# A change to a kernel

A Trainium2 kernel in Tile. Each change is traced through the code before it is run; then its result is given, and at the end why.

## The inputs

From the reference program:

~~~python
D_MODEL = 1024
BATCH = 1
SEQ = 1024
DEPTH = 1
DEC_BATCH = 8
DEC_SEQ = 1
PAST_LEN = 4096
PAGE_SIZE = 128
N_HEADS = 8
N_KV_HEADS = 2
HEAD_DIM = 64
ATTN_WIDTH = N_HEADS * HEAD_DIM
KV_WIDTH = N_KV_HEADS * HEAD_DIM
IDX_HEADS = 4
IDX_DIM = 64
TOPK_MAX = 256
Q_BLOCK = 128
GDN_HEADS = 4
GDN_DK = 128
GDN_DV = 128
GDN_KW = GDN_HEADS * GDN_DK
GDN_VW = GDN_HEADS * GDN_DV
CONV_W = 4
CONV_DIM = 2 * GDN_KW + GDN_VW
GDN_CHUNK = 64
MIX_WIDTH = ATTN_WIDTH + GDN_VW
MEM_LEN = 256
MEM_HEADS = 4
MEM_HEAD_DIM = 64
MEM_WIDTH = MEM_HEADS * MEM_HEAD_DIM
D_FF = -(-8 * D_MODEL // (3 * 256)) * 256
IN_SPLITS = (ATTN_WIDTH, KV_WIDTH, KV_WIDTH, IDX_HEADS * IDX_DIM, IDX_DIM, IDX_HEADS,
             GDN_KW, GDN_KW, GDN_VW, GDN_VW, GDN_HEADS, GDN_HEADS)
SPLIT_POINTS = tuple(int(s) for s in np.cumsum(IN_SPLITS)[:-1])
IN_WIDTH = int(sum(IN_SPLITS))
kernel_name = 'hybrid_dsa_gdn_decoder_step'
F32 = jnp.float32
~~~

The reference program's inputs, by name, type and shape:

~~~text
x_prompt: float32 [1, 1024, 1024]
x_sample: float32 [8, 1, 1024]
mem_prompt: float32 [1, 256, 1024]
cache_k: float32 [1, 320, 128, 2, 64]
cache_v: float32 [1, 320, 128, 2, 64]
cache_kidx: float32 [1, 320, 128, 64]
page_table: int32 [8, 32]
state_conv: float32 [1, 8, 3, 1536]
state_ssm: float32 [1, 8, 4, 128, 128]
cache_mem_k: float32 [1, 8, 256, 4, 64]
cache_mem_v: float32 [1, 8, 256, 4, 64]
attn_norm_g: float32 [1, 1024]
w_in: float32 [1, 1024, 3148]
q_norm_g: float32 [1, 64]
k_norm_g: float32 [1, 64]
conv_w: float32 [1, 4, 1536]
a_log: float32 [1, 4]
dt_bias: float32 [1, 4]
gdn_norm_g: float32 [1, 128]
w_out: float32 [1, 1024, 1024]
xattn_norm_g: float32 [1, 1024]
mem_norm_g: float32 [1, 1024]
w_mq: float32 [1, 1024, 256]
w_mk: float32 [1, 1024, 256]
w_mv: float32 [1, 1024, 256]
mq_norm_g: float32 [1, 64]
mk_norm_g: float32 [1, 64]
w_mo: float32 [1, 256, 1024]
ffn_norm_g: float32 [1, 1024]
w_gate: float32 [1, 1024, 2816]
w_up: float32 [1, 1024, 2816]
w_down: float32 [1, 2816, 1024]
~~~

## The kernel

This version passes the check below. Parts that the changes do not touch are left out, as marked.

~~~python
from itertools import chain, cycle
import concourse.bass as bass
import concourse.tile as tile
from concourse import mybir
F32 = mybir.dt.float32
FR = mybir.dt.float32r
BF = mybir.dt.bfloat16
I32 = mybir.dt.int32
U16 = mybir.dt.uint16
I16 = mybir.dt.int16
AF = mybir.ActivationFunctionType
OP = mybir.AluOpType
AX = mybir.AxisListType
PSUM = bass.MemoryType.PSUM
DRAM = bass.MemoryType.DRAM
D = 1024
T = 1024
NS = 8
NT = T + NS
KD = D // 128
GROUPS = ((0, 384), (384, 384), (768, 264))
GROUPS2 = ((0, 512), (512, 256), (768, 264))
HN = 512
UW = 1040
EPS = 1e-6
BIG = 1e30
C_QI, C_KI, C_GAB = 768, 1024, 3140
C_Q, C_K, C_V = 0, 512, 640
C_GQ, C_GK, C_GV, C_GZ = 1092, 1604, 2116, 2628
def f32(ap):
    return ap.bitcast(F32)
class Kernel:
    def __init__(self, tc, ins, outs):
        self.tc, self.nc, self.i, self.o = tc, tc.nc, ins, outs
        self.side, self.G = [], GROUPS
        self.set, self.set_users, self.bw = None, [], 512
    def mm(self, out, lhsT, rhs, start, stop):
        return self.nc.tensor.matmul(out, lhsT, rhs, start=start, stop=stop)
    def tr(self, out, in_, p):
        return self.nc.tensor.transpose(out, in_, self.ident[:p, :p])
    def unit(self, name, shape=None, dt=F32):
        return self.u.tile(shape or [128, UW], dt, name=name, tag="u")
    def ft(self, name, shape=None, dt=F32):
        return self.fp.tile(shape or [128, 388], dt, name=name, tag="f")
    def bt(self, name, shape=None):
        return self.hp.tile(shape or [128, self.bw], F32, name=name, tag="b", bufs=self.nB)
    def ht(self, name, shape=None, dt=F32):
        return self.hp.tile(shape or [128, 512], dt, name=name, tag="h")
    def bank(self, tag, name):
        if tag in ("ma", "mb"):
            return self.halves[:, 1 if tag == "mb" else 0]
        return self.ps.tile([128, 512], F32, name=name, tag=tag, bufs=self.nb[tag])
    def run(self, *threads):
        live = [[g, r, 0.0, u] for g, r, u in threads]
        while live:
# ... lines 56 to 66 left out
    def drain(self):
        for t in self.side:
            for _ in t[0]:
                pass
        self.side = []
    def table(self, ins, name):
        order = mybir.DependencyInfo(mybir.DependencyClass.NoSync, mybir.DependencyReason.DATA)
        dep = lambda a, b: self.tc.add_manual_dep(a.ins, b.ins.name, order, reason="activation tables")
        if name != self.set:
            pre = self.nc.scalar.preload_act_table_set(name)
            for u in self.set_users:
                dep(pre, u)
            self.set, self.set_pre, self.set_users = name, pre, []
        dep(ins, self.set_pre)
        self.set_users.append(ins)
    def exp(self, out, in_, **kw):
        self.table(self.nc.scalar.activation(out, in_, AF.Exp, **kw), "natural_log_exp_and_others")
    def ln(self, out, in_, **kw):
        self.table(self.nc.scalar.activation(out, in_, AF.Ln, **kw), "natural_log_exp_and_others")
    def silu(self, out, in_):
        self.table(self.nc.scalar.activation(out, in_, AF.Silu), "silu_and_others")
    def load_w(self, src, kt, n):
        raw = self.raw_w(kt, n)
        self.nc.sync.dma_start(raw, src.rearrange("(k p) c -> p k c", p=128))
        return self.split_w(raw)
    def raw_w(self, kt, n):
        return self.wp.tile([128, kt, n], F32, name="raw", tag="raw", bufs=2)
    def split_w(self, raw):
        shape = list(raw.shape)
        wh = self.wp.tile(shape, FR, name="wh", tag="wh", bufs=2)
        wl = self.wp.tile(shape, FR, name="wl", tag="wl", bufs=2)
        self.nc.scalar.copy(wh, raw)
        self.nc.gpsimd.tensor_sub(wl, raw, f32(wh))
        return wh, wl
    def proj(self, wh, wl, c0, m, g, ps, kt=KD, act=None, halo=0, close=True):
        g0, n = self.G[g]
        g0, n = g0 - halo, n + halo
        act = act or (lambda k: (self.AH[:, k, g0:g0 + n], self.AL[:, k, g0:g0 + n]))
        for k in range(kt):
            h, l = wh[:, k, c0:c0 + m], wl[:, k, c0:c0 + m]
            ah, al = act(k)
            self.mm(ps[:m, :n], h, ah, k == 0, False)
            self.mm(ps[:m, :n], h, al, False, False)
            self.mm(ps[:m, :n], l, ah, False, close and k == kt - 1)
    def split(self, src, h, l):
        self.nc.scalar.copy(h, src)
        self.nc.vector.tensor_sub(l, src, f32(h))
    def rstd(self, out, sums, scale):
        p = out.shape[0]
        self.ln(out, sums, bias=self.eps[:p], scale=scale)
        self.exp(out, out, scale=-0.5)
    def consts(self):
        nc, c = self.nc, self.c
        jp = c.tile([128, 128], I32, name="jp")
        nc.gpsimd.iota(jp, pattern=[[1, 128]], base=0, channel_multiplier=-1)
        self.ident = c.tile([128, 128], F32, name="ident")
        nc.vector.tensor_scalar(self.ident, jp, 0.0, None, op0=OP.is_equal)
        self.ones = c.tile([128, 128], F32, name="ones")
        nc.vector.memset(self.ones, 1.0)
        self.blk = c.tile([128, 128], F32, name="blk")
# ... lines 127 to 129 left out
        self.upper = c.tile([128, 128], F32, name="upper")
        nc.vector.tensor_scalar(self.upper, jp, 0.0, None, op0=OP.is_ge)
        self.eps = c.tile([128, 1], F32, name="eps")
        nc.vector.memset(self.eps, EPS)
        self.half = c.tile([128, 1], F32, name="half")
        nc.vector.memset(self.half, 0.5)
    def gains(self):
# ... lines 137 to 148 left out
        vc = c.tile([128, nrow], F32, name="vc")
# ... lines 150 to 154 left out
        self.alog = c.tile([128, 4], F32, name="alog")
        nc.sync.dma_start(self.alog, i["a_log"].to_broadcast([128, 4]))
        self.dtb = c.tile([128, 4], F32, name="dtb")
        nc.sync.dma_start(self.dtb, i["dt_bias"].to_broadcast([128, 4]))
    def norm_in(self, x, n, gb, dst, parts=2, banks=("sc", "sc"), eng=None):
        nc = self.nc
        xn = self.unit("xn", [128, D])
        ss = self.sm.tile([128, 2], F32, name="ss", tag="ss", bufs=3)
# ... lines 163 to 176 left out
        def load(t):
            n = 128 if t < 8 else NS
            x = self.unit("x", [128, D])
            nc.sync.dma_start(x[:n], self.i["x_prompt"][0, t * 128:(t + 1) * 128] if t < 8 else
                              self.i["x_sample"].rearrange("b o d -> (b o) d"))
            return x, n
# ... lines 183 to 193 left out
    def stage_ab(self):
        nc = self.nc
        w_in = self.i["w_in"][0]
        raw = self.raw_w(KD, 76)
        nc.sync.dma_start(raw[:, :, 0:68], w_in[:, C_KI:C_KI + 68].rearrange("(k p) c -> p k c", p=128))
        nc.sync.dma_start(raw[:, :, 68:76], w_in[:, C_GAB:C_GAB + 8].rearrange("(k p) c -> p k c", p=128))
        wh, wl = self.split_w(raw)
# ... lines 201 to 205 left out
        self.nat = self.k1.tile([128, 9, 76], F32, name="nat")
# ... lines 207 to 219 left out
        self.wi = self.k1.tile([128, 9, 4], F32, name="wi")
        nc.vector.tensor_scalar(self.wi, self.nat[:, :, 64:68], 0.5, None, op0=OP.mult)
    def stage_index_proj(self):
# ... lines 223 to 232 left out
        self.qi_s = self.k1.tile([128, 2, NS], F32, name="qi_s")
# ... lines 234 to 244 left out
    def stack(self, src, g0, n, qa, qb):
        nc = self.nc
        s = slice(g0, g0 + n)
        nc.scalar.copy(qa[0:64, s], src[0:64, :n])
        nc.vector.tensor_sub(qa[64:128, s], src[0:64, :n], f32(qa[0:64, s]))
        nc.scalar.copy(qb[64:128, s], src[64:128, :n])
        nc.vector.tensor_sub(qb[0:64, s], src[64:128, :n], f32(qb[64:128, s]))
    def stage_scores(self):
        nc = self.nc
        self.score, self.low = {}, {}
        for i in range(2, 8):
# ... lines 256 to 273 left out
            self.score[i] = self.scp.tile([128, nk], BF, name=f"score{i}")
            self.low[i] = self.lop.tile([128, nk], U16, name=f"low{i}")
            nc.scalar.copy(self.score[i], sc[:, :nk].bitcast(BF).rearrange("p (n two) -> p n two", two=2)[:, :, 1])
            nc.vector.tensor_copy(self.low[i], sc[:, :nk].bitcast(U16).rearrange("p (n two) -> p n two", two=2)[:, :, 0])
    def stage_topk(self):
        nc, K, V = self.nc, 256.0, self.nc.vector
        tl = list(range(2, 8))
        n, na = len(tl), len(tl) - 2
        t = lambda name, m=n: self.k1.tile([128, m], F32, name="tk_" + name)
        cnt, tmpc, pos, sg, ag, need, P, A, H, aim = (t(x) for x in ("cnt", "tmp", "pos", "sg", "ag", "need", "P", "A", "H", "aim"))
# ... lines 284 to 286 left out
        junk = lambda: self.tk.tile([128, 1024], BF, name="tkj", tag="junk")
        def on_dve(data, t, op, js):
            for j in js:
                i = tl[j]
                V.tensor_scalar(junk()[:, :(i + 1) * 128], data[i], t[:, j:j + 1], None, op0=op, op1=OP.add,
                                accum_out=cnt[:, j:j + 1])
                if j % 2:
                    yield
        def aims(need):
            V.tensor_copy(aim[:, :na], need[:, :na])
            for j in range(na, n):
                V.tensor_scalar(aim[:, j:j + 1], need[:, j:j + 1], 2.0, -128.0 * (tl[j] + 1), op0=OP.mult, op1=OP.add)
        def search(data, first, bits):
            V.memset(P, first + float(1 << (bits - 1)))
            for b in range(bits - 1, -1, -1):
                V.tensor_scalar(nb, P[:, na:], -1.0, 0.5, op0=OP.mult, op1=OP.add)
                for j in range(na, n):
                    nk = (tl[j] + 1) * 128
                    x = self.tk.tile([128, 1024], BF, name="tka", tag="sign")
# ... lines 306 to 312 left out
        for i in tl:
            nk = (i + 1) * 128
            w = self.tk.tile([128, 1024], BF, name="tkw", tag="w")[:, :nk]
# ... lines 316 to 324 left out
        V.tensor_scalar(pos, H, 0.0, None, op0=OP.is_ge)
# ... lines 326 to 329 left out
        for j, i in enumerate(tl):
            nk = (i + 1) * 128
            eq = self.tk.tile([128, 1024], BF, name="tkeq", tag="eq")
            V.tensor_scalar(eq[:, :nk], hi[i], H[:, j:j + 1], None, op0=OP.is_equal)
            w = self.tk.tile([128, 1024], U16, name="tkw", tag="w")
# ... lines 335 to 341 left out
        for j, i in enumerate(tl):
            nk = (i + 1) * 128
            w = self.tk.tile([128, 1024], U16, name="tkw", tag="w")[:, :nk]
            m = self.tk.tile([128, 1024], BF, name="tkm", tag="m")[:, :nk]
            eq = self.tk.tile([128, 1024], BF, name="tkeq", tag="eq")[:, :nk]
# ... lines 347 to 360 left out
    def head_norm(self, p, n, gain, out, sq, tag='mm'):
        nc = self.nc
        sq = sq[:, :n]
        nc.scalar.activation(sq, p[:, :n], AF.Square)
        p2 = self.bank(tag, "pss")
        self.mm(p2[:, :n], self.blk, sq, True, True)
        self.rstd(sq, p2[:, :n], 1.0 / 64)
        nc.vector.scalar_tensor_tensor(out, p[:, :n], gain, sq, op0=OP.mult, op1=OP.mult)
# ... lines 369 to 383 left out
    def stage_kvq(self):
        nc, V = self.nc, self.nc.vector
        w_in = self.i["w_in"][0]
        wh, wl = self.load_w(w_in[:, C_K:C_K + 128], KD, 128)
        nats = self.keep.tile([NS, 128], F32, name="knats")
# ... lines 389 to 394 left out
        wh, wl = self.load_w(w_in[:, C_V:C_V + 128], KD, 128)
        self.vnats = self.keep.tile([NS, 128], F32, name="vnats")
# ... lines 397 to 416 left out
    def stack_k(self, g):
        nc = self.nc
        h, l = (self.pp.tile([128, T], FR, name=f"k{x}{g}") for x in "hl")
# ... lines 420 to 429 left out
    def stack_q(self, i):
        nc = self.nc
        q = self.up.tile([128, 4, 128], F32, name="qld", tag="qld", bufs=1)
        nc.sync.dma_start(q, self.qscr[i // 3][:, :, 128 * (i % 3):128 * (i % 3) + 128].rearrange("t p q -> p t q"))
        qs = self.up.tile([128, 4, 2, 128], FR, name="qst", tag="qst", bufs=2)
        nc.scalar.copy(qs[0:64, :, 0], q[0:64])
        nc.vector.tensor_sub(qs[64:128, :, 0], q[0:64], f32(qs[0:64, :, 0]))
        nc.scalar.copy(qs[64:128, :, 1], q[64:128])
        nc.vector.tensor_sub(qs[0:64, :, 1], q[64:128], f32(qs[64:128, :, 1]))
        return qs
    def causal_bias(self):
        self.cbias = self.keep.tile([128, 256], F32, name="cbias")
        self.nc.vector.memset(self.cbias[:, 0:128], 0.0)
        self.nc.gpsimd.affine_select(self.cbias[:, 128:256], self.cbias[:, 0:128], pattern=[[-1, 128]], compare_op=OP.is_ge,
                                     fill=-BIG, base=0, channel_multiplier=1)
    def attend_logits(self, i, t, qs, P):
        nc, V = self.nc, self.nc.vector
        nk, g = (i + 1) * 128, t // 2
        bias = self.score[i] if i >= 2 else self.cbias[:, 128 * (1 - i):256]
        for r in range(2):
            L = self.lg.tile([128, 1024], F32, name="L", tag="L", bufs=self.nL)
            st = self.sm.tile([128, 6], F32, name="ast", tag="ast", bufs=8)
# ... lines 452 to 464 left out
    def attend_values(self, i, t, P):
        nc, V = self.nc, self.nc.vector
        g = t // 2
        q = slice(i * 128, i * 128 + 128)
        tile = lambda name, dt: self.late.tile([128, 512], dt, name=name, tag="h", bufs=self.nH)
        p = self.bank("po", "po")
        po, rs = p[:, 0:128], p[:, 128:256]
        def products(kts, h):
            for kt in kts:
                for r in range(2):
                    c = 256 * (kt - kts[0]) + 128 * r
                    self.mm(po[64 * r:64 * r + 64], self.v32[:, kt, 64 * g:64 * g + 64], h[:, c:c + 128], kt == 0, kt == i)
# ... lines 477 to 494 left out
        ob = self.late.tile([128, 128], F32, name="ob", tag="ob", bufs=2)
# ... lines 496 to 499 left out
    def stage_attend(self, qs):
        values = None
        for i in range(7, -1, -1):
            if i < 7:
                qs = self.stack_q(i)
            for t in range(4):
                if i == 7 and t == 1:
                    self.stack_k(1)
                P = []
# ... lines 509 to 517 left out
    def stage_front(self, *heads):
        for h in heads:
            yield from self.gdn_front(h)
    def scan_pair(self, th, *heads):
        yield from self.gdn_scan(th, *heads)
    def stage_tables(self):
        nc, c = self.nc, self.keep
        def t(name, shape=(128, 9, 4), pool=None):
            return (pool or c).tile(list(shape), F32, name=name)
        def bc(ap):
            return ap[:, None, :].to_broadcast([128, 9, 4])
        a, b = self.nat[:, :, 68:72], self.nat[:, :, 72:76]
        x, e, u, r, g = (t("t" + y, pool=self.k1) for y in "xeurg")
        V = nc.vector
# ... lines 532 to 534 left out
        V.tensor_scalar(u, e, 1.0, None, op0=OP.add)
# ... lines 536 to 538 left out
        V.tensor_scalar(g, u, 0.0, None, op0=OP.is_equal)
# ... lines 540 to 544 left out
        V.scalar_tensor_tensor(r, x, 0.0, r, op0=OP.max, op1=OP.add)
# ... lines 546 to 550 left out
        V.tensor_scalar(u, u, 1.0, None, op0=OP.add)
# ... lines 552 to 571 left out
        self.stT = self.k1.tile([128, 12, 24], F32, name="stT")
# ... lines 573 to 581 left out
        self.ctail = self.k1.tile([128, 3, 12], F32, name="ctail")
        self.cnew = self.k1.tile([128, NS, 12], F32, name="cnew")
        x, y = self.ht("pxj", [128, 128], I32), self.ht("pidx", [128, 128], I32)
        nc.gpsimd.iota(x, pattern=[[1, 128]], base=0, channel_multiplier=0)
        nc.gpsimd.iota(y, pattern=[[0, 128]], base=0, channel_multiplier=1)
        V.tensor_tensor(x, x, y, op=OP.bitwise_xor)
# ... lines 588 to 590 left out
        for b in (32, 64):
            m = self.keep.tile([128, 128], F32, name=f"mlev{b}")
# ... lines 593 to 597 left out
        self.bd32 = self.keep.tile([128, 128], F32, name="bd32")
        V.tensor_scalar(self.bd32, x, 32.0, -1.0, op0=OP.is_lt, op1=OP.mult)
        self.invY = self.keep.tile([64, 32, 32], F32, name="invY")
        self.invT = self.keep.tile([64, 256], F32, name="invT")
        dr = lambda name, shape: self.dr.tile(shape, F32, name=name)
# ... lines 603 to 607 left out
        self.gsam = c.tile([128, 4, 4, NS], F32, name="gsam")
        self.rq, self.rq2, self.c3 = (t(x, (128, 4, 8)) for x in ("rq", "rq2", "c3"))
        self.qsam = c.tile([128, 4, NS], F32, name="qsam")
        self.kn = c.tile([128, NT], F32, name="kn")
        self.v32 = c.tile([128, 8, 128], F32, name="v32")
    def gdn_front(self, h):
        nc, V = self.nc, self.nc.vector
# ... lines 615 to 652 left out
    def gdn_prep(self, h, part, nc4, tags):
        nc, V = self.nc, self.nc.vector
        N = 128 * nc4
        gt = lambda name, c3=True: self.gp.tile([128, nc4, 128] if c3 else [128, N], F32, name=name,
                                                tag="g" if nc4 == 4 else "qb")
        sm = lambda name: self.sm.tile([128, nc4], F32, name=name, tag=name, bufs=2)
# ... lines 659 to 664 left out
        def chunks(src):
            p = self.bank(next(tags), "pch")
            for c in range(nc4):
                self.tr(p[:, 128 * c:128 * c + 128], src[:, 128 * c:128 * c + 128], 128)
            return q3(p[:, :N])
# ... lines 670 to 747 left out
    def prep(self, nc4, tags, *heads):
        tags = cycle(tags)
        for h in heads:
            for part in range(8 // nc4):
                yield from self.gdn_prep(h, part, nc4, tags)
        if heads[0] == 0:
            yield from self.gdn_invert(0)
    def gdn_merge(self, h, quarter, th, out):
        nc, V, G = self.nc, self.nc.vector, self.nc.gpsimd
        gq = lambda name: self.gp.tile([128, 2, 128], F32, name=name, tag="m" + th, bufs=self.nM)
        sm = lambda name, shape, bufs=1: self.sm.tile(shape, F32, name=name, tag=name + th, bufs=bufs)
        bank = lambda name: self.bank("m" + th, name)
        u, qq = 2 * h + quarter // 2, quarter % 2
        A, X = gq("A"), gq("X")
        U = self.gp.tile([128, 2, 128], F32, name="Uq", tag="q" + th)
# ... lines 763 to 800 left out
    def gdn_chain(self, h, quarter, th, U, s, o):
        nc, V = self.nc, self.nc.vector
        gq = lambda name, c3=True: self.gp.tile([128, 2, 128] if c3 else [128, 256], F32, name=name, tag="q" + th)
        sm = lambda name, shape, bufs=1: self.sm.tile(shape, F32, name=name, tag=name + th, bufs=bufs)
# ... lines 805 to 814 left out
        for c in range(2):
            n = n0 + c
            r = slice(128 * c, 128 * c + 128)
            R = vb[:, c]
            p = self.bank("g" + th, "pch")
            if n:
                self.mm(p[:, 0:128], kT[:, r], s[0], True, True)
                R = sm("R", [128, 128])
# ... lines 823 to 839 left out
    def gdn_output(self, h, quarter, th, o):
        nc, V = self.nc, self.nc.vector
        gt = lambda name: self.late.tile([128, 256], F32, name=name, tag="t", bufs=4)
        sm = lambda name, shape, bufs=1: self.sm.tile(shape, F32, name=name, tag=name + th, bufs=bufs)
# ... lines 844 to 852 left out
        yield
        V.tensor_tensor(o, o, so[:, :, None].to_broadcast([128, 2, 128]), op=OP.mult)
        p = self.bank("at", "pot")
        for c in range(2):
# ... lines 857 to 861 left out
    def gdn_scan(self, th, *heads):
        units = [(h, quarter) for h in heads for quarter in range(4)]
        U, last = [], iter(())
        yield from self.gdn_merge(*units[0], th, U)
        for k, (h, quarter) in enumerate(units):
            if quarter == 0:
# ... lines 868 to 877 left out
            U = nxt
            if quarter == 3:
                self.nc.sync.dma_start(self.o["ssm_prompt"][0, 0, h], s[0])
        yield from last
    def gdn_sample(self, h):
        nc, V = self.nc, self.nc.vector
        gq = lambda name, shape: self.gp.tile(shape, F32, name=name, tag="s", bufs=self.nS)
        sm = lambda name, shape: self.sm.tile(shape, F32, name=name, tag=name, bufs=1)
# ... lines 886 to 896 left out
        vn, junk, on = vv[:, 1], jo[:, 0], jo[:, 1]
# ... lines 898 to 923 left out
        nc.scalar.activation(junk, on, AF.Square, accum_out=sc[:, 5:6])
# ... lines 925 to 936 left out
        for b2 in range(4):
            bb = slice(2 * b2, 2 * b2 + 2)
            vd = gq("vd", [NS, 2, 128])
            V.tensor_tensor(vd, vn[:, None, :].to_broadcast([NS, 2, 128]),
                            self.ident[:NS, bb, None].to_broadcast([NS, 2, 128]), op=OP.mult)
            x = st[b2]
            nc.gpsimd.tensor_tensor(x, x, self.egb[:, h, bb, None].to_broadcast([128, 2, 128]), op=OP.mult)
            p = self.bank(("at", "al")[b2 % 2], "psu")
            self.mm(p[:, :256], nat[:, 0], vd.rearrange("p b d -> p (b d)"), True, True)
# ... lines 946 to 948 left out
    def stage_conv_out(self):
        nc = self.nc
        p = self.bank("tp", "pct")
        o = self.ht("cto", [128, 2, 128])
        self.tr(p[:36, 0:128], self.ctail.rearrange("p a b -> p (a b)"), 128)
        self.tr(p[:96, 128:256], self.cnew.rearrange("p a b -> p (a b)"), 128)
        nc.scalar.copy(o[:36, 0], p[:36, 0:128])
        nc.scalar.copy(o[:96, 1], p[:96, 128:256])
        cs = self.o["conv_sample"][0]
        nc.scalar.dma_start(self.o["conv_prompt"][0, 0].rearrange("j (t c) -> (j t) c", c=128), o[:36, 0])
        for b in range(NS):
            nc.scalar.dma_start(cs[b, 2].rearrange("(t c) -> t c", c=128), o[12 * b:12 * b + 12, 1])
    def stage_sample_scores(self):
        nc, V = self.nc, self.nc.vector
        kp = self.k1
        pt = kp.tile([128, 2], I32, name="pt")
        nc.sync.dma_start(pt, self.i["page_table"].rearrange("(a b) p -> (b p) a", a=2))
        idx = kp.tile([128, 16, 2], I32, name="ptx")
# ... lines 967 to 972 left out
        for h in range(4):
            for par in range(2):
                src = qi[64 * (h % 2):64 * (h % 2) + 64, h // 2]
                for odd in range(2):
                    c = 40 * odd + 4 * par + h
                    V.tensor_copy(q2[64 * par:64 * par + 64, c:c + 64 * 3 + 1:64], src[:, odd:NS:2])
        wsel = self.tk.tile([128, 16], F32, name="wsel")
        wcol = self.tk.tile([128, 1], F32, name="wcol")
# ... lines 981 to 983 left out
        for a in range(4):
            V.tensor_tensor(wr[:, 32 * a:32 * a + 16].rearrange("p (k h) -> p k h", h=4),
                            self.wi[:NS, 8, None, :].to_broadcast([NS, 4, 4]), m[:, a], op=OP.mult)
        p = self.bank("sk", "pwc")
        self.mm(p[:, 0:1], wr, self.ones[:NS, 0:1], True, True)
        V.tensor_copy(wcol, p[:, 0:1])
        V.tensor_scalar(wsel, self.msk_g4, wcol, None, op0=OP.mult)
        src = self.i["cache_kidx"][0].rearrange("n (c j) d -> (n c) (j d)", c=16)
        self.S = kp.tile([128, 260], F32, name="S")
        ssc = self.dr.tile([16, 2048], F32, name="ssc16")
        def gather(c):
            r = [self.ht("gat") for _ in range(2)]
            for half in range(2):
                nc.gpsimd.indirect_dma_start(out=r[half], out_offset=None, in_=src,
                                             in_offset=bass.IndirectOffsetOnAxis(ap=idx[:, c, half:half + 1], axis=0))
            return r
        def finish(c, p, rel):
            self.mm(p[:16, 128:256], wsel, rel, True, True)
            o = self.tk.tile([16, 128], F32, name="s16", tag="s16")
            nc.scalar.copy(o, p[:16, 128:256])
            nc.scalar.dma_start(ssc[:, 128 * c:128 * c + 128], o)
        g, last = gather(0), None
        for c in range(16):
# ... lines 1007 to 1010 left out
            for half in range(2):
                p = self.bank("sk", "pkt")
                for j in range(4):
                    self.tr(p[:, 128 * j:128 * j + 128], g[half][:, 128 * j:128 * j + 128], 128)
# ... lines 1015 to 1019 left out
            pa = self.bank("tp", "pss")
            for odd in range(2):
                for a in range(4):
                    bb = 2 * a + odd
                    self.mm(pa[32 * a:32 * a + 32, 0:128], qz[:, bb], kts[bb // 4][:, :, 32 * (bb % 4):32 * (bb % 4) + 32],
                            odd == 0, odd == 1)
            rel = self.tk.tile([128, 128], F32, name="rel_s", tag="rel_s")
            nc.scalar.activation(rel, pa[:, 0:128], AF.Relu, scale=0.125)
            last = c, pa, rel
            yield
        finish(*last)
        p = self.bank("sk", "pqn")
        for t in range(2):
            self.tr(p[:NS, 128 * t:128 * t + 128], qi[:, t], 128)
        pr = self.ht("pr", [NS, 4, 64])
        V.tensor_tensor(pr, p[:NS, 0:256].rearrange("p (h d) -> p h d", d=64), self.nat[:NS, 8, None, 0:64].to_broadcast([NS, 4, 64]),
                        op=OP.mult)
        sn = self.ht("sn", [NS, 8])
        V.tensor_reduce(sn[:, 0:4], pr, axis=AX.X, op=OP.add)
        V.tensor_scalar(sn[:, 0:4], sn[:, 0:4], 0.125, 0.0, op0=OP.mult, op1=OP.max)
        V.tensor_mul(sn[:, 0:4], sn[:, 0:4], self.wi[:NS, 8])
        V.tensor_reduce(sn[:, 4:5], sn[:, 0:4], axis=AX.X, op=OP.add)
        V.tensor_scalar(sn[:, 4:5], sn[:, 4:5], 0.0, None, op0=OP.add)
        p = self.bank("sk", "psl")
        self.mm(p[:, 0:1], self.first16, sn[:, 4:5], True, True)
        V.tensor_tensor(self.S[:, 256:257], p[:, 0:1], self.notfirst, op=OP.add)
# ... lines 1046 to 1048 left out
    def sample_consts(self):
        nc, V = self.nc, self.nc.vector
        I = self.k1.tile
        def iota(name, shape, pattern, base, cm):
            t = self.ht(name, shape, I32)
            nc.gpsimd.iota(t, pattern=pattern, base=base, channel_multiplier=cm)
            return t
        t = iota("i_b", [NS, 64], [[1, 64]], 0, -8)
        a = self.ht("m_b0", [NS, 64])
        self.msk_b = I([NS, 64], F32, name="msk_b")
        V.tensor_scalar(a, t, 0.0, None, op0=OP.is_ge)
        V.scalar_tensor_tensor(self.msk_b, t, 8.0, a, op0=OP.is_lt, op1=OP.mult)
        t = iota("i_g4", [128, 16], [[-32, 4], [-4, 4]], 0, 1)
        a = self.ht("m_g0", [128, 16])
        self.msk_g4 = I([128, 16], F32, name="msk_g4")
        V.tensor_scalar(a, t, 0.0, None, op0=OP.is_ge)
        V.scalar_tensor_tensor(self.msk_g4, t, 4.0, a, op0=OP.is_lt, op1=OP.mult)
        x = iota("i_x", [128, 128], [[1, 128]], 0, 0)
        y = iota("i_y", [128, 128], [[0, 128]], 0, 1)
        V.tensor_tensor(x, x, y, op=OP.bitwise_xor)
        self.blk16 = I([128, 128], F32, name="blk16")
        V.tensor_scalar(self.blk16, x, 16.0, None, op0=OP.is_lt)
        t = iota("i_f", [NS, 128], [[1, 128]], 0, -16)
        self.first16 = I([NS, 128], F32, name="first16")
        V.tensor_scalar(self.first16, t, 0.0, None, op0=OP.is_equal)
        t = iota("i_p", [128, 1], [[0, 1]], 0, 1)
        V.tensor_scalar(t, t, 15, None, op0=OP.bitwise_and)
        self.notfirst = I([128, 1], F32, name="notfirst")
        V.tensor_scalar(self.notfirst, t, 0.0, -3e38, op0=OP.is_gt, op1=OP.mult)
        self.pre16 = self.keep.tile([128, 128], BF, name="pre16")
        V.tensor_sub(self.pre16, self.upper, self.ident)
        V.tensor_mul(self.pre16, self.pre16, self.blk16)
        t = iota("i_s", [128, 64], [[-16, 8], [0, 8]], 0, 1)
        a = self.ht("m_s0", [128, 64])
        self.seqsel = self.keep.tile([128, 64], F32, name="seqsel")
        V.tensor_scalar(a, t, 0.0, None, op0=OP.is_ge)
        V.scalar_tensor_tensor(self.seqsel, t, 16.0, a, op0=OP.is_lt, op1=OP.mult)
        t = iota("i_t", [64, 8], [[-8, 8]], 0, 1)
        a = self.ht("m_t0", [64, 8])
        self.bsel = self.keep.tile([64, 8], F32, name="bsel")
        V.tensor_scalar(a, t, 0.0, None, op0=OP.is_ge)
        V.scalar_tensor_tensor(self.bsel, t, 8.0, a, op0=OP.is_lt, op1=OP.mult)
        y = iota("i_pos", [128, 8, 32], [[-2, 8], [-128, 32]], 8191, 0)
        pr = iota("i_pr", [128, 1], [[0, 1]], 0, 1)
        u = self.ht("i_u", [128, 1], I32)
        off = self.ht("posoff", [128, 2])
        V.tensor_scalar(u, pr, 7, None, op0=OP.bitwise_and)
        V.tensor_scalar(off[:, 0:1], u, -16.0, None, op0=OP.mult)
        V.tensor_scalar(u, pr, 3, 1, op0=OP.logical_shift_right, op1=OP.bitwise_and)
        V.tensor_sub(off[:, 0:1], off[:, 0:1], u)
        self.rpos = I([128, 260], F32, name="rpos")
        V.memset(self.rpos, 8191.0 - 4096.0)
        V.tensor_scalar(self.rpos[:, 0:256], y.rearrange("p a b -> p (a b)"), off[:, 0:1], None, op0=OP.add)
        self.iota16 = self.keep.tile([128, 16], F32, name="iota16")
        nc.gpsimd.iota(self.iota16, pattern=[[1, 16]], base=0, channel_multiplier=0, allow_small_or_imprecise_dtypes=True)
        jj = iota("i_j", [128, 2, 8, 2, 8], [[8, 2], [0, 8], [1, 2], [16, 8]], 0, 0)
        V.tensor_scalar(u, pr, 5, 1, op0=OP.logical_shift_right, op1=OP.logical_shift_left)
        V.tensor_copy(off[:, 1:2], u)
        self.jT = self.keep.tile([128, 256], F32, name="jT")
        V.tensor_scalar(self.jT, jj.rearrange("p a b c d -> p (a b c d)"), off[:, 1:2], None, op0=OP.add)
    def stage_sample_topk(self):
        nc, V, K, N = self.nc, self.nc.vector, 256.0, 257
        kp, S = self.k1, self.S
        t1 = lambda n, dt=F32: kp.tile([128, 1], dt, name="sk_" + n)
        B, tmp, pos, sg, ag, need, P, dig = (t1(n) for n in ("B", "tmp", "pos", "sg", "ag", "need", "P", "dig"))
        t7 = lambda n, dt=F32: kp.tile([128, 7], dt, name="sk_" + n)
        cnt, T7, junk7, step = (t7(n) for n in ("cnt", "T", "junk7", "step"))
        cb, thr = t1("cb", BF), t7("thr", I32)
        ss = kp.tile([128, 15], F32, name="sk_ss")
        hi = kp.tile([128, 260], BF, name="sk_hi")
        lo = kp.tile([128, 260], U16, name="sk_lo")
        eq = kp.tile([128, 260], BF, name="sk_eq")
        y = kp.tile([128, 260], U16, name="sk_y")
        junk = self.tk.tile([128, 4, 260], BF, name="sk_junk")
        w = kp.tile([128, 260], F32, name="sk_w")
        self.sel = sel = self.keep.tile([128, 260], F32, name="sk_sel")
        V.tensor_copy(hi[:, :N], S.bitcast(BF).rearrange("p (n two) -> p n two", two=2)[:, :N, 1])
        def count(data, op, *ts):
            n = len(ts)
            for j, t in enumerate(ts):
                V.tensor_scalar(junk[:, j % 4, :N], data[:, :N], t, None, op0=op, op1=OP.add, accum_out=cnt[:, j:j + 1])
            p = self.bank("sk", "pcn")
            self.mm(p[:, 0:n], self.blk16, cnt[:, 0:n], True, True)
            return p[:, 0:n]
        for j in range(7):
            V.memset(step[:, j:j + 1], float(j + 1))
        c = count(hi, OP.is_ge, 0.0)
        V.tensor_scalar(pos, c, K, None, op0=OP.is_ge)
        V.tensor_scalar(B, pos, 65536.0, -65536.0, op0=OP.mult, op1=OP.add)
        V.tensor_scalar(sg, pos, 2.0, -1.0, op0=OP.mult, op1=OP.add)
# ... lines 1139 to 1142 left out
        H = f32(thr)
        for b, n in [(b, 7) for b in range(12, -1, -3)]:
            V.tensor_scalar(thr[:, :n], step[:, :n], ss[:, b:b + 1], B, op0=OP.mult, op1=OP.add)
            c = count(hi, OP.is_ge, *(H[:, j:j + 1] for j in range(n)))
            V.tensor_scalar(junk7[:, :n], c, K, None, op0=OP.is_ge, op1=OP.add, accum_out=dig)
            V.scalar_tensor_tensor(B, dig, ss[:, b:b + 1], B, op0=OP.mult, op1=OP.add)
            yield
        V.tensor_copy(thr[:, 0:1], B)
        H = H[:, 0:1]
        c = count(hi, OP.is_gt, H)
        V.tensor_scalar(need, c, -1.0, K, op0=OP.mult, op1=OP.add)
        V.tensor_scalar(eq[:, :N], hi[:, :N], H, None, op0=OP.is_equal)
        V.tensor_scalar(w[:, :N], S.bitcast(U16).rearrange("p (n two) -> p n two", two=2)[:, :N, 0], sg, ag, op0=OP.mult, op1=OP.add)
        V.tensor_mul(lo[:, :N], w[:, :N], eq[:, :N])
        def radix(data, bits):
            V.memset(P, 0.0)
            for b, n in [(bits - 1, 1)] + [(b, 7) for b in range(bits - 4, -1, -3)]:
                V.tensor_scalar(T7[:, :n], step[:, :n], float(1 << b), P, op0=OP.mult, op1=OP.add)
                c = count(data, OP.is_ge, *(T7[:, j:j + 1] for j in range(n)))
                V.tensor_scalar(junk7[:, :n], c, need, None, op0=OP.is_ge, op1=OP.add, accum_out=dig)
                V.scalar_tensor_tensor(P, dig, float(1 << b), P, op0=OP.mult, op1=OP.add)
                yield
        yield from radix(lo, 16)
        c = count(lo, OP.is_gt, P)
        V.tensor_sub(need, need, c)
        V.scalar_tensor_tensor(eq[:, :N], lo[:, :N], P, eq[:, :N], op0=OP.is_equal, op1=OP.mult)
        V.tensor_scalar(sel[:, :N], lo[:, :N], P, None, op0=OP.is_gt)
        V.scalar_tensor_tensor(sel[:, :N], hi[:, :N], H, sel[:, :N], op0=OP.is_gt, op1=OP.add)
        V.tensor_mul(y[:, :N], eq[:, :N], self.rpos[:, :N])
        yield from radix(y, 13)
        V.scalar_tensor_tensor(sel[:, :N], y[:, :N], P, sel[:, :N], op0=OP.is_ge, op1=OP.add)
        yield
    def stage_sample_rows(self):
        nc, V, sel = self.nc, self.nc.vector, self.sel
        sm = lambda name, shape, dt=F32: self.sm.tile(shape, dt, name=name, tag=name, bufs=1)
        gq = lambda name, shape, dt=F32: self.gp.tile(shape, dt, name=name, tag="r", bufs=5)
        ph = sm("sr_ph", [128, NS], I32)
        for q in range(4):
            nc.sync.dma_start(ph[32 * q:32 * q + 32], self.i["page_table"].rearrange("b p -> p b"), allow_slow_non_contiguous=True)
        cb, tmp, self.selself = sm("sr_cb", [128, 1], BF), sm("sr_tmp", [128, 1]), sm("selself", [64, 1])
        p1, p2 = sm("sr_p1", [128, NS]), sm("sr_p2", [128, NS], I32)
        w = gq("sr_w", [128, 256])
        V.tensor_tensor_scan(w, self.ones[:, 0:1].to_broadcast([128, 256]), sel[:, :256], 0.0, op0=OP.mult, op1=OP.add)
        V.tensor_copy(cb, w[:, 255:256])
        p = self.bank("al", "pof")
        self.mm(p[:, 0:1], self.pre16, cb, True, True)
        V.tensor_copy(tmp, p[:, 0:1])
        V.scalar_tensor_tensor(w, w, tmp, sel[:, :256], op0=OP.add, op1=OP.mult)
        self.mm(p[:64, 4:5], self.seqsel, sel[:, 256:257], True, True)
        V.tensor_copy(self.selself, p[:64, 4:5])
        yield
        p = self.bank("at", "pwt")
        for half in range(2):
            self.tr(p[:, 128 * half:128 * half + 128], w[:, 128 * half:128 * half + 128], 128)
        sl, ia, ic = (gq("sr_" + x, [128, 256], I32) for x in ("sl", "ia", "ic"))
        V.tensor_scalar(sl, p[:, 0:256], -1.0, None, op0=OP.add)
        V.tensor_scalar(ia, sl, 4, None, op0=OP.arith_shift_right)
        V.tensor_scalar(ic, sl, 15, None, op0=OP.bitwise_and)
        V.tensor_scalar(p2, ph, 1, None, op0=OP.arith_shift_right)
        V.tensor_copy(p1, p2)
        V.tensor_scalar(p2, ph, 1, 7, op0=OP.bitwise_and, op1=OP.logical_shift_left)
        lov = gq("sr_lov", [128, 2, NS, 16])
        for half in range(2):
            V.tensor_tensor(lov[:, half], self.jT.rearrange("p (a b c) -> p a b c", a=2, c=16)[:, half],
                            p2[:, :, None].to_broadcast([128, NS, 16]), op=OP.add)
        yield
        cols = lambda t, half, b: t.rearrange("p (a b c) -> p a b c", a=2, c=16)[:, half, b, :, None].to_broadcast([128, 16, 16])
        iob = self.iota16[:, None, :].to_broadcast([128, 16, 16])
        f = sm("sr_f", [16, NS, 2, 16])
        for b in range(NS):
            p = self.bank("al", "pcm")
            for half in range(2):
                hot, rv = gq("sr_hot", [128, 2, 16, 16], BF), gq("sr_rv", [128, 16, 2, 16], BF)
                V.tensor_tensor(hot[:, 0], cols(ia, half, b), iob, op=OP.is_equal)
                V.tensor_tensor(hot[:, 1], cols(ic, half, b), iob, op=OP.is_equal)
                nc.scalar.activation(rv[:, :, 0], hot[:, 1], AF.Copy, scale=p1[:, b:b + 1])
                V.tensor_tensor(rv[:, :, 1], hot[:, 1], lov[:, half, b, :, None].to_broadcast([128, 16, 16]), op=OP.mult)
                for k in range(16):
                    self.mm(p[:16, 0:32], hot[:, 0, k], rv[:, k].rearrange("p a b -> p (a b)"), half == 0 and k == 0,
                            half == 1 and k == 15)
            nc.scalar.copy(f[:, b], p[:16, 0:32].rearrange("p (a c) -> p a c", c=16))
            yield
        fi = gq("sr_fi", [16, NS, 16], I32)
        V.scalar_tensor_tensor(fi, f[:, :, 0], 256.0, f[:, :, 1], op0=OP.mult, op1=OP.add)
        scr = self.dr.tile([NS, 256], I32, name="slots")
        nc.sync.dma_start(scr.rearrange("b (a c) -> a b c", c=16), fi)
        self.rows = sm("rows_s", [128, NS, 2], I32)
        nc.sync.dma_start(self.rows, scr.rearrange("b (h p) -> p b h", p=128), allow_slow_non_contiguous=True)
        yield
    def stage_sample_attend(self):
        nc, V = self.nc, self.nc.vector
        sa = lambda name, shape, bufs=1, dt=F32: self.late.tile(shape, dt, name=name, tag=name, bufs=bufs)
# ... lines 1235 to 1242 left out
        L = sa("Ls", [64, 260], 1)
        def gather(src, b):
            g = [sa("kg", [128, 128], 4) for _ in range(2)]
            for half in range(2):
                off = bass.IndirectOffsetOnAxis(ap=self.rows[:, b, half:half + 1], axis=0)
                nc.gpsimd.indirect_dma_start(out=g[half], out_offset=None, in_=src, in_offset=off)
            return g
        nxt = gather(kc, 0)
# ... lines 1251 to 1277 left out
        ps = sa("psf", [64, 8], 1)
# ... lines 1279 to 1329 left out
    def residual(self, o, g, p):
        nc = self.nc
        g0, n = self.G[g]
        x, sq = self.xT[:, o, g0:g0 + n], self.sq[:, g0:g0 + n]
        nc.vector.tensor_add(x, x, p[:, :n])
        if o == 0:
            nc.scalar.activation(sq, x, AF.Square)
        else:
            t = self.bt("sqt")
            nc.scalar.activation(t[:, :n], x, AF.Square)
            nc.gpsimd.tensor_add(sq, sq, t[:, :n])
    def scaled(self, g, gain, rs):
        nc = self.nc
        g0, n = self.G[g]
        s = slice(g0, g0 + n)
        for k in range(KD):
            nc.scalar.activation(self.AH[:, k, s], self.xT[:, k, s], AF.Copy, scale=gain[:, k:k + 1])
            nc.vector.scalar_tensor_tensor(self.AL[:, k, s], self.xT[:, k, s], gain[:, k:k + 1], f32(self.AH[:, k, s]),
                                           op0=OP.mult, op1=OP.subtract)
        self.rms(g, rs)
    def rms(self, g, rs):
        g0, n = self.G[g]
        s = slice(g0, g0 + n)
        p = self.bank("sc", "pnt")
        self.mm(p[:, :n], self.ones, self.sq[:, s], True, True)
        self.rstd(rs[:, s], p[:, :n], 1.0 / D)
    def normed(self, out, k, s):
        self.nc.vector.scalar_tensor_tensor(out, self.xT[:, k, s], self.g_f[:, k:k + 1], self.rs[:, s], op0=OP.mult, op1=OP.mult)
    def stage_mem_kv(self):
        nc, V = self.nc, self.nc.vector
        gb = self.unit("gb", [128, D])
        nc.sync.dma_start(gb, self.i["mem_norm_g"].to_broadcast([128, D]))
        mh, ml = ([self.mkp.tile([128, 2, 256], FR, name="m" + x, tag="h", bufs=8) for _ in range(4)] for x in "hl")
        for t in range(2):
# ... lines 1364 to 1368 left out
        for which in range(2):
            dst = self.o["memv_prompt" if which else "memk_prompt"][0, 0].rearrange("(m p) h d -> p m (h d)", p=128)
            for t in range(2):
# ... lines 1372 to 1379 left out
                if which == 0:
                    self.head_norm(p, 256, self.g_mk, mt, self.bt("sq"), "sc")
                    for s in range(2):
                        src = mt[64 * s:64 * s + 64]
                        a, b = slice(64 * s, 64 * s + 64), slice(64 - 64 * s, 128 - 64 * s)
                        H, L = self.mkh[:, 2 * t + s], self.mkl[:, 2 * t + s]
# ... lines 1386 to 1398 left out
    def mem_q(self, *groups):
        nc, V = self.nc, self.nc.vector
        base = self.G[groups[0]][0]
        self.mq[base // 512] = mq = [self.mkp.tile([128, 512], FR, name="mq", tag="mq", bufs=4) for _ in range(4)]
        for g in groups:
            self.scaled(g, self.g_x, self.rs)
        for _ in range(0):
# ... lines 1406 to 1419 left out
    def mem_attend(self, t, *pairs):
        nc, V = self.nc, self.nc.vector
        big = lambda name, dt=F32: self.mkp.tile([128, 512], dt, name=name, tag="h", bufs=8)
        lt, pt_ = (('sc', 'sk'), ('sc', 'sk'))[t]
        def logits(pair, hd):
            pl = self.bank(lt, "pml")
# ... lines 1426 to 1431 left out
            st = self.sm.tile([128, 4, 2], F32, name="mst", tag="mst", bufs=6)
            P = big("mP")
# ... lines 1434 to 1439 left out
        def transposed(P):
            pt = self.bank(pt_, "pmt")
            for m in range(2):
                for j in range(2):
                    self.tr(pt[:, 256 * m + 128 * j:256 * m + 128 * j + 128], P[:, 256 * j + 128 * m:256 * j + 128 * m + 128], 128)
            h = big("mph")
            nc.scalar.copy(h, pt)
            return h
        for pair in pairs:
# ... lines 1449 to 1455 left out
            p = self.bank("mm", "pmo")
            po, pr = p[:, 0:256], p[:, 256:512]
            for m in range(2):
                for s in range(2):
# ... lines 1460 to 1470 left out
    def both(self, *pairs):
        a, b = self.mem_attend(0, *pairs), self.mem_attend(1, *pairs)
        for _ in zip(a, b):
            yield
        for _ in chain(a, b):
            yield
# ... lines 1477 to 1494 left out
    def mem_sample(self):
        nc, V = self.nc, self.nc.vector
        big = lambda name, shape: self.mkp.tile(shape, F32, name=name, tag="hs", bufs=2)
        qz = self.mkp.tile([128, 2, NS, 4], F32, name="mqz")
# ... lines 1499 to 1504 left out
        def load(src, b):
            x = self.mkp.tile([128, 2, 256], F32, name="mkv", tag="ks", bufs=2)
            nc.gpsimd.dma_start(x, self.i[src][0, b].rearrange("(m p) h d -> p m (h d)", p=128))
            return x
# ... lines 1509 to 1520 left out
        L = self.bt("mLs", [128, 2, 256])
        st = self.sm.tile([128, 4, 2], F32, name="mss", tag="mss", bufs=1)
# ... lines 1523 to 1549 left out
    def stage_mem(self):
# ... lines 1551 to 1554 left out
        E = self.E
# ... lines 1556 to 1558 left out
        self.tp = self.tc.alloc_tile_pool(name="T", bufs=1, side="right")
        self.T = {t: tuple(self.tp.tile([128, 4, HN + NS], FR, name=f"T{t}{x}") for x in "hl") for t in (2, 3, 4)}
        self.run([self.combine(), 1.0, 0], [chain(*(self.early(u) for u in range(E + 6, 11))), 3.0, 0])
        self.nc.sync.dma_start(self.scrT, self.xT)
    def combine(self):
        G, V = self.nc.gpsimd, self.nc.vector
# ... lines 1565 to 1585 left out
    def corner(self, wh, wl, p, j):
        for k in range(4 * j, 4 * j + 4):
            self.three(p, wh[:, k], wl[:, k], self.AH[:, k, :HN], self.AL[:, k, :HN], k % 4 == 0, k % 4 == 3)
    def three(self, p, h, l, ah, al, first, last):
        self.mm(p, h, ah, first, False)
        self.mm(p, h, al, False, False)
        self.mm(p, l, ah, False, last)
    def keep_p1(self, s1, p):
        self.nc.gpsimd.memset(s1[:, HN:], 0.0)
        self.nc.scalar.copy(s1[:, :HN], p)
# ... lines 1596 to 1610 left out
    def first(self, u, kind, s1, p, sg):
        V = self.nc.vector
        if kind == "gate":
            V.tensor_add(sg[:, 0], s1, p)
            self.silu(sg[:, 0], sg[:, 0])
        else:
            V.tensor_add(sg[:, 1], s1, p)
            self.nc.gpsimd.tensor_mul(sg[:, 1], sg[:, 0], sg[:, 1])
            self.nc.sync.dma_start(self.scrF[2 * u, :, 0:HN], sg[:, 1])
    def unit_product(self, u):
        nc, V = self.nc, self.nc.vector
# ... lines 1622 to 1628 left out
        for kind in ("gate", "up"):
# ... lines 1630 to 1639 left out
            def total(x, y, op=V.tensor_sub):
                t = self.gw.tile([128, 4, 128], F32, name="S", tag="S", bufs=3)
                op(t, x, y)
                return t
            def halve(j, x):
                h, l = (self.gw.tile([128, 4, 128], FR, name="s" + y, tag="s" + y, bufs=7) for y in "hl")
                nc.scalar.copy(h, x)
                nc.gpsimd.tensor_sub(l, x, f32(h))
                parts[j] = h, l
# ... lines 1649 to 1656 left out
            def product(j, op, name):
                h, l = parts[j]
                banks = []
                for c in halves:
                    p = self.bank("g", name)
                    for k in range(4):
                        self.three(p[:, :w // 2], h[:, k], l[:, k], *ops[op](k, c), k == 0, k == 3)
                    banks.append(p)
                return banks
            def plus(out, x, banks):
                for p, c in zip(banks, halves):
                    V.tensor_add(out[:, c], x[:, c], p[:, :w // 2])
# ... lines 1669 to 1677 left out
            uu = self.gv.tile([128, 2, w], F32, name="uu", tag="uu", bufs=3)
# ... lines 1679 to 1703 left out
        nc, V = self.nc, self.nc.vector
# ... lines 1705 to 1731 left out
    def fetch(self, f, h, l, s):
        a = self.unit("af")[:, :s.stop - s.start]
        self.nc.sync.dma_start(a, self.scrF[f, :, s])
        self.split(a, h[:, s], l[:, s])
    def stage_down(self, after_units):
# ... lines 1737 to 1749 left out
        more = [[self.du.tile([128, UW], FR, name="d" + x, tag="d")[:, :NT] for x in "hl"] for _ in range(7)]
# ... lines 1751 to 1756 left out
    def build(self):
        tc, nc = self.tc, self.nc
        P = tc.alloc_tile_pool
        self.nb = {"mm": 3, "tp": 1, "sc": 2, "sk": 2}
        self.ps = P(name="ps", bufs=1, space=PSUM)
# ... lines 1762 to 1764 left out
        self.AH = self.act.tile([128, KD, NT], FR, name="AH")
        self.AL = self.act.tile([128, KD, NT], FR, name="AL")
# ... lines 1767 to 1769 left out
        self.fp = P(name="fp", bufs=8)
# ... lines 1771 to 1773 left out
        self.k1 = P(name="k1", bufs=1, side="right")
# ... lines 1775 to 1799 left out
        self.ps = P(name="psA", bufs=1, space=PSUM)
        self.halves = self.ps.tile([128, 2, 256], F32, name="halves")
# ... lines 1802 to 1818 left out
        self.ps = P(name="psB", bufs=1, space=PSUM)
        self.wp = P(name="wB", bufs=1, side="right")
        self.u = P(name="uB", bufs=5)
        self.scrT, self.scrF = self.dr.tile([128, KD, NT], F32, name="scrT"), self.dr.tile([22, 128, NT], F32, name="scrF")
        self.E, self.scrS = 0, self.dr.tile([11, 128, 2, HN + NS], F32, name="scrS")
        self.keep = P(name="keepB", bufs=1)
        k = lambda name, shape, dt=F32: self.keep.tile(shape, dt, name=name)
# ... lines 1826 to 1830 left out
        m = lambda name, shape, dt=FR: self.mkp.tile(shape, dt, name=name)
# ... lines 1832 to 1838 left out
        self.ps = P(name="psG", bufs=1, space=PSUM)
# ... lines 1840 to 1843 left out
        def after_units():
            for p in (self.tp, self.gw, self.gv):
                p.release()
            self.keep = P(name="keepD", bufs=1)
            self.xT = self.keep.tile([128, KD, NT], F32, name="xT")
            self.du = P(name="du", bufs=14)
# ... lines 1850 to 1852 left out
    def sample_gen(self):
        yield from self.stage_sample_scores()
        yield from self.stage_sample_topk()
_INS = ['x_prompt', 'x_sample', 'mem_prompt', 'cache_k', 'cache_v', 'cache_kidx', 'page_table', 'state_conv', 'state_ssm',
# ... lines 1857 to 1859 left out
_OUTS = [('y_prompt', (1, 1024, 1024)), ('y_sample', (8, 1, 1024)), ('k_prompt', (1, 1, 1024, 2, 64)),
# ... lines 1861 to 1864 left out
def kernel(**inputs):
# ... lines 1866 to 1870 left out
    for name in _INS:
        a = _np.ascontiguousarray(inputs[name])
        arrays[f"in_{name}"] = a
        ins[name] = nc.dram_tensor(f"in_{name}", a.shape, mybir.dt.from_np(a.dtype), kind="ExternalInput").ap()
    for name, shape in _OUTS:
        outs[name] = nc.dram_tensor(f"out_{name}", shape, F32, kind="ExternalOutput").ap()
# ... lines 1877 to 1881 left out
~~~

## The check

Each version is built for the chip and then run in the instruction-level simulator with its race detector on. The run must end, and the outputs must be finite and agree with the reference within bounds. A version can fail by a data race, a semaphore race, a deadlock, NaN or inf, wrong values, a read of memory that it has not written, or a refusal by the build. The simulator fills memory that was never written with NaN and refuses most reads of bytes that still belong to an earlier tile. Tile gives a tile its slot at its first write; tiles of one tag take their slots in the order in which the code first writes them, while other ready work may be reordered; a deadlock over slots is found when the kernel is built.

## Change 1, to the kernel above

~~~diff
--- before.py
+++ after.py
@@ -1088,17 +1088,16 @@
         self.bsel = self.keep.tile([64, 8], F32, name="bsel")
         V.tensor_scalar(a, t, 0.0, None, op0=OP.is_ge)
         V.scalar_tensor_tensor(self.bsel, t, 8.0, a, op0=OP.is_lt, op1=OP.mult)
-        y = iota("i_pos", [128, 8, 32], [[-2, 8], [-128, 32]], 8191, 0)
+        y = iota("i_c", [128, 128], [[0, 16], [1, 8]], 0, 0)
         pr = iota("i_pr", [128, 1], [[0, 1]], 0, 1)
         u = self.ht("i_u", [128, 1], I32)
         off = self.ht("posoff", [128, 2])
         V.tensor_scalar(u, pr, 7, None, op0=OP.bitwise_and)
-        V.tensor_scalar(off[:, 0:1], u, -16.0, None, op0=OP.mult)
-        V.tensor_scalar(u, pr, 3, 1, op0=OP.logical_shift_right, op1=OP.bitwise_and)
-        V.tensor_sub(off[:, 0:1], off[:, 0:1], u)
-        self.rpos = I([128, 260], F32, name="rpos")
-        V.memset(self.rpos, 8191.0 - 4096.0)
-        V.tensor_scalar(self.rpos[:, 0:256], y.rearrange("p a b -> p (a b)"), off[:, 0:1], None, op0=OP.add)
+        V.tensor_copy(off[:, 0:1], u)
+        self.rank = [I([128, 128], BF, name="rank") for _ in range(4)]
+        for m, op in zip(self.rank, (OP.is_lt, OP.is_gt, OP.is_equal)):
+            V.scalar_tensor_tensor(m, y, off[:, 0:1], self.blk16, op0=op, op1=OP.mult)
+        V.scalar_tensor_tensor(self.rank[3], self.upper, -1.0, self.rank[2], op0=OP.add, op1=OP.mult)
         self.iota16 = self.keep.tile([128, 16], F32, name="iota16")
         nc.gpsimd.iota(self.iota16, pattern=[[1, 16]], base=0, channel_multiplier=0, allow_small_or_imprecise_dtypes=True)
         jj = iota("i_j", [128, 2, 8, 2, 8], [[8, 2], [0, 8], [1, 2], [16, 8]], 0, 0)
@@ -1118,7 +1117,6 @@
         hi = kp.tile([128, 260], BF, name="sk_hi")
         lo = kp.tile([128, 260], U16, name="sk_lo")
         eq = kp.tile([128, 260], BF, name="sk_eq")
-        y = kp.tile([128, 260], U16, name="sk_y")
         junk = self.tk.tile([128, 4, 260], BF, name="sk_junk")
         w = kp.tile([128, 260], F32, name="sk_w")
         self.sel = sel = self.keep.tile([128, 260], F32, name="sk_sel")
@@ -1168,9 +1166,21 @@
         V.scalar_tensor_tensor(eq[:, :N], lo[:, :N], P, eq[:, :N], op0=OP.is_equal, op1=OP.mult)
         V.tensor_scalar(sel[:, :N], lo[:, :N], P, None, op0=OP.is_gt)
         V.scalar_tensor_tensor(sel[:, :N], hi[:, :N], H, sel[:, :N], op0=OP.is_gt, op1=OP.add)
-        V.tensor_mul(y[:, :N], eq[:, :N], self.rpos[:, :N])
-        yield from radix(y, 13)
-        V.scalar_tensor_tensor(sel[:, :N], y[:, :N], P, sel[:, :N], op0=OP.is_ge, op1=OP.add)
+        run = kp.tile([128, 257], BF, name="sk_run")
+        V.memset(run[:, 0:1], 0.0)
+        ep = kp.tile([128, 256], BF, name="sk_ep")
+        V.tensor_copy(ep.rearrange("p (g j) -> p j g", j=8), eq[:, :256].rearrange("p (j g) -> p j g", g=32))
+        V.tensor_tensor_scan(run[:, 1:], self.ones[:, 0:1].to_broadcast([128, 256]), ep, 0.0, op0=OP.mult, op1=OP.add)
+        p = self.bank("sk", "prk")
+        less, more, same, odd = self.rank
+        for m, x in ((less, run[:, None, 0:256:8].to_broadcast([128, 8, 32])), (more, run[:, None, 8:257:8].to_broadcast([128, 8, 32])),
+                     (same, run[:, 1:].rearrange("p (g j) -> p j g", j=8)), (odd, eq[:, :256].rearrange("p (j g) -> p j g", g=32))):
+            self.mm(p[:, 0:256].rearrange("p (j g) -> p j g", g=32), m, x, m is less, m is odd)
+        for m in (less, more, same):
+            self.mm(p[:, 256:257], m, run[:, 256:257], m is less, m is same)
+        V.scalar_tensor_tensor(w[:, :256], p[:, :256], need, eq[:, :256], op0=OP.is_le, op1=OP.mult)
+        V.scalar_tensor_tensor(w[:, 256:257], p[:, 256:257], need, eq[:, 256:257], op0=OP.is_lt, op1=OP.mult)
+        V.tensor_add(sel[:, :N], sel[:, :N], w[:, :N])
         yield
     def stage_sample_rows(self):
         nc, V, sel = self.nc, self.nc.vector, self.sel
~~~

### Trace

1. The diff, hunk by hunk.
   - `sample_consts`: iota `i_pos` becomes `i_c`, [128, 128] int32, tag "h". `off[:, 0:1]` now holds p & 7. `rpos` (pool k1) goes.
   - The same hunk adds `self.rank`, four bf16 [128, 128] tiles from `I = self.k1.tile`, all with `name="rank"`, written by four vector instructions.
   - `stage_sample_topk`, first hunk: tile `sk_y` goes.
   - Second hunk: the product with `rpos`, `radix(y, 13)` and the closing `is_ge` go. New are `sk_run` [128, 257], `sk_ep` [128, 256], one "sk" bank `prk`, seven matmuls, two writes of `w` and one add into `sel`.

2. Old meaning. `rpos` is 8191 - (128g + 16(p & 7) + 2j + ((p >> 3) & 1)) at column 32j + g. Ties are therefore taken in the order g, p & 7, j, then bit 3 of p, all inside a block of 16 partitions. Column 256 has position 4096, the last. The new rank must count tied elements in that order.

3. Does the running sum index correctly? `ep` at 8g + j takes `eq` at 32j + g. `run[0]` is 0 and `run[k+1]` is the sum through k. The slice `0:256:8` gives 0, 8, ..., 248, which is 32 values, each the sum before g. The slice `8:257:8` gives 8, ..., 256, again 32 values, each the sum through g. `run[:, 1:]` viewed "(g j) -> j g" gives `run[8g + j + 1]`, the sum through (g, j). At j=7, g=31 it reads `run[256]`, the last column. All indices stay in bounds.

4. Are the masks the right way round? The matmul computes lhsT.T @ rhs, so the partition of a mask is the contributor k and its column is the receiver m. `is_lt` gives (m & 7) < (k & 7): the contributor is later in p & 7, and is paired with the sum before g. `is_gt` marks an earlier contributor, paired with the sum through g. `is_equal` pairs with the sum through (g, j). `jp` is column minus partition, so `upper - 1` is -1 where m < k; times the equal mask it leaves k = m + 8. For m = 3, k = 11, it subtracts partition 11's tie at the same (g, j), which lies after partition 3's. For m = 11 nothing is subtracted. The ranks are inclusive, so `is_le` against `need` is right.

5. Column 256: `less`, `more` and `same` together cover all 16 partitions of a block, so the sum is the total of ties before it, and `is_lt` admits it only when a place remains. That agrees with the old order.

6. Does bf16 lose counts? A partition has at most 256 ties, and bf16 holds every integer through 256. The masks are 0, 1 or -1 and PSUM accumulates in fp32. The arithmetic is exact.

7. Does the second accumulation group harm the first? The first group runs on columns 0 to 255: start on `less`, stop on `odd`. Then column 256 starts on `less`. The Trainium skill's "PSUM — Partial Sum Buffer" says the first matmul clears bits over the bank, not data. The group on columns 0 to 255 has finished by then, so its values stand. 257 fp32 values take 1028 bytes of a 2 KiB bank.

8. Operands: `w` has one PSUM input with an SBUF scalar `need` and an SBUF `eq`, so only one tensor comes from PSUM. The matmuls take bf16 on both sides. `run[:, 0:1]` is zeroed before it is read and the scan writes 1 to 256. `w[:, :256]` and `w[:, 256:257]` cover the 257 columns added to `sel`. Whether the builder accepts a bf16 scan output is not settled by printed text; the scan's result is exact anyway.

9. Tag "h" in `sample_consts`: `y`, `pr`, `u`, `off` and then `jj` are taken in the same order as before. `y` is last read by the three masks, ahead of `jj`. `off[:, 0:1]` is last read there too. `blk16` and `upper` are written earlier under those names. This lifetime is unchanged.

10. How many slots do the four `rank` tiles have? `self.k1 = P(name="k1", bufs=1, side="right")`, and the comprehension passes neither `tag` nor `bufs`. Tiles of one tag that pass no `bufs` of their own share the pool's `bufs` slots, and a tile without `tag=` or `offset=` takes its name as its tag. Much of the rest of the code is written to that: many names in bufs=1 pools are made distinct (`f"mlev{b}"`, `f"T{t}{x}"`, `"sk_" + n`), while many repeats carry a count, such as `name="mq", tag="mq", bufs=4`, and `sa("kg", [128, 128], 4)`. So four tiles tagged "rank" share one slot of 256 bytes per partition.

11. Running the slot by hand. The `is_lt` write takes the slot for rank[0]. The `is_gt` write is the first write of rank[1] and needs rank[0] released, which depends on all its accessors. Those include the `less` matmul on columns 0 to 255 and the `less` matmul on column 256, both far later in `stage_sample_topk`.

12. Could those readers be hoisted to free the slot? The first `less` matmul needs `run`, which is possible without rank[1]. The second writes the same bank `p` after `more`, `same` and `odd`. The `more` matmul reads rank[1], whose write waits for the slot. The order is therefore: rank[1] write waits on the last `less` matmul, that matmul waits on the `more` matmul through the bank, and `more` waits on the rank[1] write. The cycle closes.

13. A second cycle: rank[3] is computed from `self.rank[2]`, so its first write reads a tile holding the very slot it must obtain. With one slot, rank[2] cannot be released before the instruction that reads it and that itself waits for the slot. No reordering breaks this.

14. Would stale bytes be met earlier? No: the slot is withheld until release, so nothing is overwritten early; allocation stops instead. Space is no issue, since k1 loses 1040 and 520 bytes and gains about 514, 512 and the one mask slot.

15. Weighing: the ranking arithmetic, masks, indices and bank use hold. The certain fault is four live tiles on one slot, with two cycles independent of schedule. The forecast is a deadlock over slots found at build. The residual doubt is whether the builder keys untagged tiles by name, which the naming habits in the kernel support.

Verdict before the run: it deadlocks (chance of passing: 7 in 100).

### Result

The version deadlocked.

~~~text
DeadlockException: Deadlock detected!
Tile rank_601 (needed by I-605, InstTensorScalarPtr from kernel.py::1099) is waiting for a slot of tag 'rank' (without tag= or offset=, a tile's tag is its name) of pool 'k1' (bufs=1); all of that tag's slots are held by rank_600.
Tile z_3607 (needed by I-3608, InstTensorScalarPtr from kernel.py::635) is waiting for a slot of tag 'f' of pool 'fp' (bufs=8); all of that tag's slots are held by raw_3604, y_3224, y_3299, y_3347, y_3405, y_3491, y_3533, y_3603.
Tile pm_3816 (needed by I-3817, InstMatmult from kernel.py::38) is waiting for a slot of tag 'mm' of pool 'ps' (bufs=3); all of that tag's slots are held by pm_3661, pm_3694, pm_3752.
Tile wh_4191 (needed by I-4193, InstTensorCopy from kernel.py::98) is waiting for a slot of tag 'wh' (without tag= or offset=, a tile's tag is its name) of pool 'w' (bufs=2); all of that tag's slots are held by wh_3812, wh_4007.
Tile raw_4960 (needed by I-4961, InstDMACopy from kernel.py::90) is waiting for a slot of tag 'raw' (without tag= or offset=, a tile's tag is its name) of pool 'w' (bufs=2); all of that tag's slots are held by raw_4189, raw_4392.
If the tiles on a line above must be live at the same time, raise bufs= for their tag or give some of them another tag.
  line 1887, in kernel: with tile.TileContext(nc, schedule_with_timeline_sim=True) as tc:
~~~

## Trying a fix

Step 10 found this fault, and step 12 its cycle: `rank_601`, needed by I-605 at line 1099, the mask loop's write, waits for the one slot of tag 'rank' in `k1` (bufs=1), held by `rank_600`. A repair must give four simultaneously live masks four slots; distinct names do that.

~~~diff
--- before.py
+++ after.py
@@ -1095,5 +1095,5 @@
         V.tensor_scalar(u, pr, 7, None, op0=OP.bitwise_and)
         V.tensor_copy(off[:, 0:1], u)
-        self.rank = [I([128, 128], BF, name="rank") for _ in range(4)]
+        self.rank = [I([128, 128], BF, name=f"rank{x}") for x in range(4)]
         for m, op in zip(self.rank, (OP.is_lt, OP.is_gt, OP.is_equal)):
             V.scalar_tensor_tensor(m, y, off[:, 0:1], self.blk16, op0=op, op1=OP.mult)
~~~

Four tags give each mask its own slot, so no mask write waits for another mask's readers, and the waits on the other tags should clear with them. The masks now take 1024 bytes per partition; with `sk_run` and `sk_ep` the pool `k1` gains about 2050 and loses 1560. That growth of about 490 bytes is the main risk, with the bf16 scan output next; the ranking arithmetic holds by steps 3 to 6. Chance of passing: 83 in 100.

The patched version passed the check.

The run confirms that distinct names cure the fault: the masks live together, and the edit adds no ordering and keeps the whole ranking change. It gives up 768 bytes per partition against one shared slot; the pass shows the growth in `k1` fits. `bufs=4` on the same line would serve as well, though no run tested it. The patched version was not run on a chip.

## Why change 1 failed

The deciding rule is that a tile without `tag=` or `offset=` takes its name as its tag, and tiles of one tag that pass no `bufs` of their own share the pool's `bufs` slots; the message states the first half. Before the change, `rpos` and `sk_y` stood here under names of their own, so each had its own slot in `k1` and neither waited for the other's readers.

On a chip. The build stops while the instructions are being ordered, so no program exists and nothing reaches a chip.

The trace in hindsight. The forecast was right, and step 10 decided it; step 11 named the pair that the message prints. Step 10 inferred the name-as-tag rule partly from naming habits; the message states it, which settles the doubt left in step 15.

The second cycle, in step 13, is not named by the message; distinct names remove it too. Step 8 left open whether a bf16 scan output is accepted. The patched version keeps that line, so the builder accepts it. The ranking argument of steps 2 to 7 fits the pass.

To carry over. When several tiles share a tag, given outright or by one name reused without a tag, count how many must be live together against the `bufs` of that tag, and look for a tile whose first write reads, or must come before a reader of, the tile whose slot it needs.
